# A change to a kernel

A Trainium2 kernel in raw Bass. Each change is traced through the code before it is run; then its result is given, and at the end why.

## The inputs

From the reference program:

~~~python
D_MODEL = 1024
BATCH = 1
SEQ = 128
DEPTH = 2
DEC_BATCH = 1
DEC_SEQ = 128
PAST_LEN = 128
GRID_W = 64
ROPE_BASE = 10000.0
HEAD_DIM = 64
A_HEADS = 6
A_KV_HEADS = 2
A_GROUP = A_HEADS // A_KV_HEADS
WINDOW = 128
WBLK = 128
B_HEADS = 4
NA_KH = 8
NA_KW = 16
C_HEADS = 6
C_Q_RANK = 256
C_KV_RANK = 128
C_NOPE = 64
C_ROPE = 32
C_V = 64
MIX_W = (A_HEADS + B_HEADS + C_HEADS) * HEAD_DIM
IN_WIDTHS = (A_HEADS * HEAD_DIM, A_KV_HEADS * HEAD_DIM, A_KV_HEADS * HEAD_DIM,
             B_HEADS * HEAD_DIM, B_HEADS * HEAD_DIM, B_HEADS * HEAD_DIM,
             C_Q_RANK, C_KV_RANK, C_ROPE)
IN_COLS = sum(IN_WIDTHS)
HEAD_SCALE = HEAD_DIM ** -0.5
C_SCALE = (C_NOPE + C_ROPE) ** -0.5
QBLK = 128
N_EXPERTS = 64
TOP_K = 6
MOE_GROUPS = 8
MOE_TOPK_GROUPS = 4
D_EXPERT = 256
D_SHARED = 256
ROUTED_SCALE = 2.5
MOE_BLK = 128
NEG = -1e30
EPS = 1e-6
kernel_name = "hybrid_dit_prefix_step"
~~~

The reference program's inputs, by name, type and shape:

~~~text
x_prompt: float32 [1, 128, 1024]
x_sample: float32 [1, 128, 1024]
cache_a_k: float32 [1, 2, 128, 2, 64]
cache_a_v: float32 [1, 2, 128, 2, 64]
cache_b_k: float32 [1, 2, 128, 4, 64]
cache_b_v: float32 [1, 2, 128, 4, 64]
cache_c_kv: float32 [1, 2, 128, 128]
cache_c_krope: float32 [1, 2, 128, 32]
c: float32 [1, 1024]
c_ctx: float32 [1024]
norm1_g: float32 [2, 1024]
norm2_g: float32 [2, 1024]
w_ada: float32 [2, 1024, 6144]
b_ada: float32 [2, 6144]
w_in: float32 [2, 1024, 1824]
a_sink: float32 [2, 6]
b_rpb: float32 [2, 4, 15, 31]
c_q_norm_g: float32 [2, 256]
c_w_uq: float32 [2, 256, 576]
c_kv_norm_g: float32 [2, 128]
c_w_ukv: float32 [2, 128, 768]
w_out: float32 [2, 1024, 1024]
router_w: float32 [2, 1024, 64]
router_bias: float32 [2, 64]
exp_w_gate: float32 [2, 64, 1024, 256]
exp_w_up: float32 [2, 64, 1024, 256]
exp_w_down: float32 [2, 64, 256, 1024]
sh_w_gate: float32 [2, 1024, 256]
sh_w_up: float32 [2, 1024, 256]
sh_w_down: float32 [2, 256, 1024]
final_norm_g: float32 [1024]
~~~

## The kernel

This version passes the check below. Parts that the changes do not touch are left out, as marked.

~~~python
from contextlib import ExitStack
import numpy as np
import concourse.bass as bass
from concourse import mybir
F32 = mybir.dt.float32
BF16 = mybir.dt.bfloat16
I32 = mybir.dt.int32
ALU = mybir.AluOpType
ACT = mybir.ActivationFunctionType
AX = mybir.AxisListType
P = 128
DEPTH, D, T = 2, 1024, 128
KD = D // P
NG = 2
# ... lines 15 to 21 left out
O_QA, O_KA, O_VA, O_QB, O_KB, O_VB, O_CQ, O_CKV, O_KR, IN_COLS = OFF
NZ = IN_COLS // 4
HEAD_SCALE = HD ** -0.5
C_SCALE = CD ** -0.5
# ... lines 26 to 29 left out
E, TOP_K, GROUPS, TOP_G, DE = 64, 6, 8, 4, 256
PER = E // GROUPS
ROUTED_SCALE = 2.5
XU = 32
NU = E + XU + 2
FEW = {"S": 1, "D": 2, "Q": 4}
# ... lines 36 to 39 left out
LOOP = 10
SHARED = (6, 8, 9)
PLAN = 2
# ... lines 43 to 59 left out
    for i, (kind, u) in enumerate(ORDER):
# ... lines 61 to 73 left out
    place, before, holds = [], [], {}
# ... lines 75 to 127 left out
    for kind, u in ORDER:
# ... lines 129 to 133 left out
def backbone(nc, I, consts, skew, rows, O):
    y_prompt, y_sample, new_ak, new_av, new_bk, new_bv, new_ckv, new_kr = O
    ctx = ExitStack()
    with ctx:
# ... lines 138 to 151 left out
        def sem(name):
            return ctx.enter_context(nc.semaphore(name))
        ring_buf = sb("ring", [P, NSLOT * SLOT])
        ring = ring_buf[:].rearrange("p (q w) -> p q w", q=NSLOT)
        xt = sb("xt", [P, KD, NG * T])
# ... lines 157 to 161 left out
        h2 = attn[:, 0:NG * D].rearrange("p (t d) -> p t d", t=NG)
# ... lines 163 to 167 left out
        csilu = sb("csilu", [P, KD, 32])
        ada_sb = sb("ada_sb", [P, 512])
        ctanh = sb("ctanh", [P, NG, KD])
# ... lines 171 to 173 left out
        ms = sb("ms", [P, NG])
        parts = sb("parts", [P, NG, 2])
        rs = sb("rs", [P, NG])
        rdiag = sb("rdiag", [P, NG, T])
        shr = sb("shr", [P, NG * E])
# ... lines 179 to 187 left out
        st = sb("st", [P, 4])
# ... lines 189 to 218 left out
        lg = score_view([NG, E])
        mask = shr[:].rearrange("p (t e) -> p t e", t=NG)
# ... lines 221 to 233 left out
        inr = count_view([E], XU)
# ... lines 235 to 240 left out
        key = list_view([3], E)
        kdiag = list_view([E], E)
        cmpk = list_view([E], E)
        place = list_view([2], E)
        ohr = list_view([E], E)
# ... lines 246 to 256 left out
        sa = moe_view([512])
        ysb = moe_view([D])
        sht = moe_view([2, NG * T])
        shift_rows = kt_buf[:, KEYT * KH * T - NG * D:]
        x1g = kt_buf[:, 0:KD * NG * T].rearrange("p (c n) -> p c n", c=KD)
        last_gains = heads[:, 0:D]
        root = rdiag
# ... lines 264 to 266 left out
        ps = ctx.enter_context(nc.psum_tensor("ps", [P, 8, 512], F32))
        ident = tbl[:, C_ID:C_ID + P]
        xview = ps[:, 0:4, :].rearrange("p b (c n) -> p (b c) n", c=2)
# ... lines 270 to 295 left out
        s_const = sem("s_const")
        s_x = sem("s_x")
        s_vec, s_more_vec = sem("s_vec"), sem("s_more_vec")
        s_small, s_gain, s_router = sem("s_small"), sem("s_gain"), sem("s_router")
        s_skew, s_bias = sem("s_skew"), sem("s_bias")
        s_shift = sem("s_shift")
        s_ring = [sem(f"s_ring{q}") for q in range(NSLOT)]
# ... lines 303 to 322 stand in the diff
            p = PLACE_OF[n]
            return (behind[l] * SLOT // CHUNK + p) % RCH if p < RCH else p
# ... lines 325 to 333 left out
        def down_of(c):
            return chunk(c).rearrange("p (k d) -> p k d", k=2)
# ... lines 336 to 342 left out
        def load_of(part, i, e):
            return LOADS.index((part, i, e))
# ... lines 345 to 400 left out
        def copy_set(eng, n, on_act):
            kind, i = head_sets[n]
            bank = (n + 2) % 6
            scale = 1.0
# ... lines 405 to 411 left out
            else:
                d, at = (P, i) if kind == "q" else (CD, PAIRS + i)
                scale = HEAD_SCALE if kind == "q" else C_SCALE
# ... lines 415 to 422 left out
        def _(sp):
# ... lines 424 to 469 left out
            for l in range(DEPTH):
# ... lines 471 to 522 left out
                        attention_loads(l)
                        router_loads(l)
                def load(part, e, c, there):
# ... lines 526 to 534 stand in the diff
                    for g, name in enumerate(("sh_w_gate", "sh_w_up")):
                        sp.dma_start(sh_gate_up[:, g], I[name][l].rearrange("(k p) f -> p k f", p=P)
                                     ).then_inc(s_shared, 16)
                for n in range(AHEAD):
# ... lines 539 to 544 left out
                    if p in (0, 3):
                        before = es[p // 3 - NSLOT]
                        sp.wait_ge(S["ada_mm"] if before[0] == "ada" else S["win_mm"],
# ... lines 548 to 550 left out
                    if p == 6:
                        sp.wait_ge(S["y_mm"], KD * (l + 1))
                    if p == WIDE_C:
                        sp.wait_ge(S["ssq"], 2 * l + 1)
# ... lines 555 to 561 left out
                for i, (kind, u) in enumerate(ORDER):
# ... lines 563 to 579 left out
                    if i == DOWN_LOAD:
# ... lines 581 to 583 left out
                        sp.dma_start(sh_down, I["sh_w_down"][l].rearrange("(k p) d -> p k d", p=P)).then_inc(s_shared, 16)
                    ids = []
                    waited = None
                    for part in PARTS:
                        halved = part == "down" and i == STEPS - 1
                        n = load_of(part, i, 0)
                        for e in range(FEW[kind]):
                            if BEFORE[n + e] is not None:
# ... lines 592 to 594 left out
                                    settle()
                                    waited = (part_b, step_b)
                            c = chunk_of(l, n + e)
# ... lines 598 to 609 stand in the diff
                sp.dma_start(y_prompt[0][:, h * 512:(h + 1) * 512], wide[:, 0, h * 512:(h + 1) * 512]).then_inc(s_y, 16)
                sp.wait_ge(S["fin_a"], h + 1)
                sp.dma_start(y_sample[0][:, h * 512:(h + 1) * 512], wide[:, 1, h * 512:(h + 1) * 512]).then_inc(s_y, 16)
# ... lines 613 to 615 left out
        def _(pool):
# ... lines 617 to 626 left out
            pool.memset(csilu[:], 0.0).then_inc(s_set, 1)
# ... lines 628 to 643 left out
                pool.tensor_tensor(rs[:], ms[:], mhalf[:, 0:NG], ALU.pow).then_inc(S["rs"], 1)
# ... lines 645 to 674 left out
                pool.tensor_tensor(rs[:], ms[:], mhalf[:, 0:NG], ALU.pow).then_inc(S["rs"], 1)
# ... lines 676 to 679 left out
            pool.tensor_tensor(rs[:], ms[:], mhalf[:, 0:NG], ALU.pow).then_inc(S["rs"], 1)
        @block.tensor
        def _(pe):
# ... lines 683 to 798 left out
            for l in range(DEPTH):
# ... lines 800 to 1018 left out
                for t in range(NG):
                    for c in range(KD):
                        pe.matmul(ps[:, 2 + 2 * t + c // 4, (c % 4) * P:(c % 4 + 1) * P], x1g[:, c, t * T:(t + 1) * T],
                                  ident, start=(c % 4 == 0), stop=False, is_transpose=True, skip_group_check=True)
                pe.wait_ge(s_shift, 32 * (l + 1))
                for t in range(NG):
                    pe.wait_ge(S["root"], 2 * l + t + 1)
                    for h in range(2):
                        last = pe.matmul(ps[:, 2 + 2 * t + h, :], root[:, t, :],
                                         shift_rows.rearrange("p (c g n) -> p g c n", c=KD, g=NG)[:, t, 4 * h:4 * h + 4, :],
                                         start=False, stop=True, skip_group_check=True)
                    last.then_inc(S["h2_s"], 1)
                unread(1, 1, 1)
                pe.wait_ge(S["mask"], l + 1)
                pe.matmul(ps[:, 6, 0:E], tbl[:, C_UP:C_UP + P], mask[:, 0, :], start=True, stop=True)
                pe.matmul(ps[:, 6, E:2 * E], tbl[:, C_UP:C_UP + P], mask[:, 1, :], start=True, stop=False)
                pe.matmul(ps[:, 6, E:2 * E], ones[:], mask[:, 0, :], start=False, stop=True)\
                    .then_inc(S["pos_mm"], 1)
                for i in range(NG):
# ... lines 1038 to 1050 stand in the diff
                        last = pe.transpose(ps[0:E, 6, i * T:(i + 1) * T], src, ident)
                    last.then_inc(S["exp_t"], 1)
                def slots_by_unit():
                    pe.wait_ge(S["exp_c"], l + 1)
                    for i in range(4):
                        last = pe.matmul(ps[:, 7, i * E:(i + 1) * E], by_expert[:, i * T:(i + 1) * T], ohr[:],
                                         start=True, stop=True)
                    last.then_inc(S["unit_mm"], 1)
                def shared_gate_up(t):
                    pe.wait_ge(s_shared, 48 * l + 48)
                    pe.wait_ge(S["htn"], l + 1)
# ... lines 1062 to 1075 left out
                def count_units():
                    pe.wait_ge(S["nb"], l + 1)
                    pe.matmul(ps[0:XU, 7, 128:128 + 2 * E], nbb[:, 0:XU], tbl[0:E, C_CUM:C_CUM + 2 * E],
                              start=True, stop=True).then_inc(S["cum_mm"], 1)
                def units_by_expert():
                    pe.wait_ge(S["inr"], l + 1)
                    pe.transpose(ps[0:E, 7, 0:XU], inr[:], ident[0:XU, 0:XU]).then_inc(S["one_t"], 1)
# ... lines 1083 to 1090 left out
                def gather(G):
                    pe.wait_ge(S["sel"], G + 1)
                    yield
                    for b in range(2):
                        for c in range(4 * b, 4 * b + 4):
                            for t in range(NG):
                                last = pe.matmul(ps[:, 4 + b, (c % 4) * P:(c % 4 + 1) * P],
                                                 h2[:, t, c * P:(c + 1) * P], pick[:, t, :],
                                                 start=(t == 0), stop=(t == NG - 1))
                        last.then_inc(S["ga" if b == 0 else "gb"], 1)
# ... lines 1101 to 1106 stand in the diff
                                n = load_of(part, i, e)
# ... lines 1108 to 1123 stand in the diff
                    for part, signal, b in (("gate", "gl", 6), ("up", "gu", 7)):
                        if end and b == 7:
                            add_step_before()
                            for _ in range(WARM_LAST):
                                pe.matmul(ps[:, 7, :], ident, tbl[:, 0:512], start=True, stop=True)
# ... lines 1129 to 1138 left out
                        if b == 7 and i == PLAN + 1:
                            pe.wait_ge(S["inr"], l + 1)
# ... lines 1141 to 1151 left out
                        last.then_inc(S[signal], 1)
# ... lines 1153 to 1160 left out
                    pe.wait_ge(S["sw"], G + 1)
                    pe.wait_ge(S["a"], J + 1)
                    for t in range(NG):
                        pe.transpose(ps[:, 7, t * T:(t + 1) * T], pickw[:, t, :], ident)
                    for c in range(2):
                        last = pe.transpose(ps[:, 7, 256 + c * P:256 + (c + 1) * P], act_[:, 0, c:DE:2], ident)
                    last.then_inc(S["tt"], 1)
                    if i == 0:
                        slots_by_expert()
                    if not end:
# ... lines 1171 to 1205 stand in the diff
                next(g)
                next(g)
                order_experts()
# ... lines 1209 to 1218 left out
                pe.wait_ge(S["xga"], done + (LOOP + l + 1))
                pe.wait_ge(S["xgb"], done + (LOOP + l + 1))
                pe.wait_ge(S["ya"], done + LOOP)
                pe.wait_ge(S["yb"], done + LOOP)
# ... lines 1223 to 1227 left out
            for i in range(4):
# ... lines 1229 to 1233 left out
                last.then_inc(S["x2_t"], 1)
        @block.scalar
        def _(act):
# ... lines 1237 to 1241 left out
            def squares(stream, at):
                for i in range(4):
                    act.wait_ge(stream, at + i + 1)
                    act.activation(wide[:].rearrange("p a b -> p (a b)")[:, i * 512:(i + 1) * 512],
                                   xt[:].rearrange("p a b -> p (a b)")[:, i * 512:(i + 1) * 512],
                                   ACT.Square).then_inc(S["sq"], 1)
            act.dma_start(ident, consts[:, C_ID:C_ID + P]).then_inc(s_const, 16)
            act.dma_start(vec_rows[V_C:V_C + KD, 0, :], I["c_ctx"].rearrange("(r p) -> r p", p=P)).then_inc(s_const, 16)
            act.dma_start(vec_rows[V_C + KD:V_B, 0, :], I["c"][0].rearrange("(r p) -> r p", p=P)).then_inc(s_const, 16)
            act.dma_start(vec_rows[V_B:V_N1, 0, :], I["b_ada"][0].rearrange("(r p) -> r p", p=P)).then_inc(s_vec, 16)
# ... lines 1252 to 1262 stand in the diff
            act.dma_start(tbl[:, 0:C_ID], consts[:, 0:C_ID]).then_inc(s_const, 16)
            act.dma_start(tbl[:, C_ID + P:], consts[:, C_ID + P:]).then_inc(s_const, 16)
            done = xdone = 0
            for l in range(DEPTH):
                mod = modl[:, l]
                if l:
                    squares(S["x2"], 4 * (l - 1))
                act.wait_ge(S["hn"], 2 * l + 1)
                act.wait_ge(S["mod"], 2 * l + 1)
                for c in range(4, KD):
                    for g in range(NG):
                        last = act.activation(ht[:, c, g * T:(g + 1) * T], ht[:, c, g * T:(g + 1) * T], ACT.Identity,
                                              scale=gs1[:, c, g:g + 1], bias=mod[:, c, g:g + 1])
                last.then_inc(S["ht_a"], 1)
                act.wait_ge(S["zl_mm"], l + 1)
                for t in range(NG):
                    act.activation(wide[:, t, 0:CQ], ps[:, 4 * t + 3, O_CQ - 3 * NZ:O_CKV - 3 * NZ], ACT.Square,
                                   accum_out=st[:, t:t + 1])
# ... lines 1281 to 1316 left out
                def key_copy(n):
                    act.wait_ge(S["p_t"], NSG * l + n + 1)
                    if n >= 2:
                        act.wait_ge(S["pv"], NPAIR * l + n // 2)
                    act.activation(pt[:, n % 2, :], ps[:, P_BANK[n % 2], :], ACT.Copy).then_inc(S["pt_c"], 1)
                probs(0)
                for n in range(NSG):
                    if n + 1 < NSG:
                        probs(n + 1)
                    if n == 0:
                        act.wait_ge(S["row_t"], l + 1)
                        act.activation(row16, ps[0:16, 6, 0:P], ACT.Copy)
                        for g in range(NG):
                            last = act.activation(row2[:, g * E:(g + 1) * E], ps[0:NG, 6, P:P + E], ACT.Copy,
                                                  scale=ident[0:NG, g:g + 1])
                        last.then_inc(S["row_c"], 1)
                    key_copy(n)
                for c in range(KD):
                    act.wait_ge(S["x1"], KD * l + c + 1)
                    o = (c % 4) * 256
# ... lines 1337 to 1343 stand in the diff
                act.wait_ge(s_out, 96 * (l + 1))
                for t in range(NG):
                    act.wait_ge(S["h2_s"], 2 * l + t + 1)
                    act.activation(h2[:, t, :].rearrange("p (b c a) -> p c a b", b=KD, c=KD),
                                   ps[:, 2 + 2 * t:4 + 2 * t, :].rearrange("p h (c a b) -> p (h c) a b", c=KD // 2, b=KD),
                                   ACT.Copy, scale=rs[:, t:t + 1]).then_inc(S["h2"], 1)
                def copy_second(G):
                    act.wait_ge(S["gb"], G + 1)
                    act.activation(xg[:, 4:8, :].rearrange("p a b -> p (a b)"), ps[:, 5, :], ACT.Copy)\
                        .then_inc(S["xgb"], 1)
                def step(J, G, shared=None, end=False):
                    act.wait_ge(S["gl"], J + 1)
                    if shared is not None:
                        act.wait_ge(S["sh_a"], 2 * l + shared + 1)
                    act.activation(th[:], ps[:, 6, 0:DE], ACT.Tanh, scale=0.5).then_inc(S["th"], 1)
                    act.wait_ge(S["tt"], J + 1)
                    act.activation(sa[:], ps[:, 7, :], ACT.Copy).then_inc(S["sa"], 1)
                    if not end:
                        copy_second(G + 1)
                    if shared is not None:
                        act.wait_ge(S["sh_t"], 2 * l + shared + 1)
# ... lines 1365 to 1370 stand in the diff
                def shared_tanh(t):
                    act.wait_ge(S["sh_mm"], 2 * l + t + 1)
                    act.activation(th[:], ps[:, 7, 0:DE], ACT.Tanh, scale=0.5).then_inc(S["sh_th"], 1)
# ... lines 1374 to 1389 left out
                step(done + (STEPS - 1), done + (STEPS + l), end=True)
                done = done + STEPS
            for h in range(2):
# ... lines 1393 to 1399 stand in the diff
                act.activation(wide[:, 1, h * 512:(h + 1) * 512], wide[:, 1, h * 512:(h + 1) * 512], ACT.Copy,
                               scale=rs[:, 1:2]).then_inc(S["fin_a"], 1)
        @block.vector
        def _(dve):
# ... lines 1404 to 1408 left out
            def mean_square(n, b):
                dve.wait_ge(S["ssq"], n - 1)
                dve.tensor_scalar(ms[:], ps[:, b, 0:4].rearrange("p (g c) -> p g c", g=NG)[:, :, 0], 1.0 / D, EPS,
                                  ALU.mult, ALU.add).then_inc(S["ms"], 1)
            def diagonals(n):
                dve.wait_ge(S["rs"], n)
                for g in range(NG):
                    last = dve.tensor_scalar(rdiag[:, g, :], ident, rs[:, g:g + 1], None, ALU.mult)
                last.then_inc(S["rdiag"], 1)
            def shape(chunks, gs, shift, mod):
                for c in chunks:
                    for g in range(NG):
                        last = dve.tensor_scalar(ht[:, c, g * T:(g + 1) * T], ht[:, c, g * T:(g + 1) * T],
                                                 gs[:, c, g:g + 1], mod[:, shift + c, g:g + 1], ALU.mult, ALU.add)
                return last
# ... lines 1424 to 1437 stand in the diff
            diagonals(1)
            dve.wait_ge(S["open_t"], COLS_TURNED)
            then(dve.tensor_copy(colsl[:], ps[:, 4, 0:DEPTH * P].rearrange("p (l r) -> p l r", l=DEPTH)[:, :, 0:V_ROWS]))
            dve.wait_ge(S["rs_mm"], 1)
            dve.wait_ge(S["xt_c"], 2)
            normed(0, 4, 5)
            normed(4, KD, 5).then_inc(S["hn"], 1)
            def split_modulation(h):
                dve.wait_ge(S["half_mm"], 2 * h + 2)
                dve.tensor_copy(ada_sb[:, h * 256:(h + 1) * 256], ps[:, 7, h * 256:(h + 1) * 256]).then_inc(S["half_d"], 1)
                dve.wait_ge(S["open_t"], HALVES_TURNED + h)
                for s in range(2):
                    lo = KD * s + 4 * h
# ... lines 1451 to 1455 left out
                last.then_inc(S["half_d"], 1)
                dve.wait_ge(S["half_d"], 2 * h + 2)
# ... lines 1458 to 1469 left out
                    dve.tensor_tensor(ada_sb[:], ps[:, 7, :], ada_sb[:], ALU.add).then_inc(S["ada_c"], 1)
                else:
                    dve.tensor_copy(ada_sb[:], ps[:, 7, :]).then_inc(S["ada_c"], 1)
            def ada_add(n):
                al, third = (ada_late[0] + ada_late[1])[n]
                dve.wait_ge(S["ada_t"], n + 1)
                lo = 16 * third
# ... lines 1477 to 1486 left out
            for l in range(DEPTH):
                mod, cols = modl[:, l], colsl[:, l]
# ... lines 1489 to 1498 left out
                    dve.tensor_copy(ada_sb[:], ps[:, 7, :]).then_inc(S["ada_c"], 1)
# ... lines 1500 to 1506 left out
                def move_z(t, n):
# ... lines 1508 to 1510 left out
                    lo = O_KA if n == 0 else n * NZ
# ... lines 1512 to 1611 left out
                        dve.tensor_copy(shr[:], ps[:, 6, 2 * P:3 * P]).then_inc(S["shr"], 1)
# ... lines 1613 to 1627 left out
                for c in range(KD):
# ... lines 1629 to 1634 left out
                    last.then_inc(S["x1"], 1)
                    dve.wait_ge(S["x1"], KD * l + c + 1)
# ... lines 1637 to 1639 left out
                    last.then_inc(S["x1g"], 1)
                    if 1 <= c < KD - 1:
                        dve.wait_ge(S["sq"], (KD + 4) * l + c + 1)
                        if c > 1:
                            dve.wait_ge(S["acc"], (KD - 2) * l + c - 1)
                        o = (c % 4) * 256
                        dve.tensor_tensor(wide[:, 0, 0:256], wide[:, 0, 0:256], wide[:, c // 4, o:o + 256], ALU.add)\
                            .then_inc(S["acc"], 1)
                mean_square(2 * l + 2, 0)
                dve.wait_ge(S["rs"], 2 * l + 2)
                dve.wait_ge(S["shr"], l + 1)
                dve.wait_ge(S["logit"], l + 1)
                for t in range(NG):
                    last = dve.scalar_tensor_tensor(lg[:, t, :], ps[:, 1, t * E:(t + 1) * E], rs[:, t:t + 1],
# ... lines 1654 to 1660 stand in the diff
                    for g in range(GROUPS):
                        last = dve.max(top8[:, t, g, :], selv[:, t, g * PER:(g + 1) * PER])
                then(last)
# ... lines 1664 to 1683 left out
                dve.tensor_scalar(mask[:], repl[:], 2.0 * NEG, None, ALU.is_lt).then_inc(S["mask"], 1)
# ... lines 1685 to 1708 left out
                def weigh(kind, u, G):
                    few, w = FEW[kind], SLOTS[kind]
                    at = wu[:, :, bass.ds(u, few)] if not isinstance(u, int) else wu[:, :, u:u + few]
                    dve.wait_ge(S["sel"], G + 1)
# ... lines 1713 to 1719 left out
                                             ALU.mult, ALU.mult)
                then(last)
                dve.wait_ge(S["cnt_mm"], l + 1)
# ... lines 1723 to 1744 stand in the diff
                then(dve.tensor_scalar(cnt[:], tbl[0:E, C_OVER:C_OVER + 4], cap_e[:, 1:2], None, ALU.is_lt))
                then(dve.tensor_reduce(key[:, 1:2], cnt[:], AX.X, ALU.add))
                dve.tensor_scalar(nbb[:], ones[0:E, :], key[:, 1:2], None, ALU.mult).then_inc(S["nb"], 1)
                def slots_by_expert():
                    dve.wait_ge(S["exp_t"], l + 1)
                    dve.tensor_copy(by_expert[:], ps[0:E, 6, :]).then_inc(S["exp_c"], 1)
                def slots_by_unit():
                    dve.wait_ge(S["unit_mm"], l + 1)
# ... lines 1753 to 1755 left out
                    dve.wait_ge(S["exp_c"], l + 1)
                    dve.tensor_scalar(beyond[:], by_expert[:, 0:2 * T], cap_e[:, 0:1], None, ALU.subtract)
                    dve.wait_ge(S["units"], l + 1)
                def count_units():
                    dve.wait_ge(S["cum_mm"], l + 1)
# ... lines 1761 to 1772 left out
                    dve.tensor_scalar(diag[:, XU:2 * XU], ident[0:XU, 0:XU], uv[:, 3:4], None, ALU.mult)\
                        .then_inc(S["inr"], 1)
# ... lines 1775 to 1782 left out
                def slots_beyond():
# ... lines 1784 to 1786 left out
                        dve.tensor_tensor(posu[:, t, E:E + XU], ps[:, 7, 256 + t * XU:256 + (t + 1) * XU],
                                          urow[:, 0:XU], ALU.subtract)
                        dve.tensor_copy(wu[:, t, E:E + XU], ps[:, 7, 256 + (2 + t) * XU:256 + (3 + t) * XU])
# ... lines 1790 to 1795 stand in the diff
                        dve.wait_ge(S["sw"], G + 1)
                        choose(kind, u)
                    dve.wait_ge(S["th"], J + 1)
                    dve.scalar_tensor_tensor(a1[:], th[:], 1.0, ps[:, 6, 0:DE], ALU.add, ALU.mult).then_inc(S["cval"], 1)
                    dve.wait_ge(S["cval"], J + 1)
                    dve.wait_ge(S["gu"], J + 1)
                    dve.tensor_tensor(act_[:, 0, :], a1[:], ps[:, 7, 0:DE], ALU.mult).then_inc(S["a"], 1)
                    if kind is not None:
                        copy_first(G + 1)
                    dve.wait_ge(S["tt"], J + 1)
                    if kind is not None:
                        weigh(kind, u, G + 1)
# ... lines 1808 to 1813 stand in the diff
                    if i == PLAN:
                        count_units()
                    if i == PLAN + 1:
                        units_by_expert()
                    if i == PLAN + 2:
                        slots_beyond()
                        diagonals(2 * l + 2)
                    if i == SHARED[0] - 1:
                        dve.wait_ge(S["rs_mm"], 2 * l + 2)
# ... lines 1823 to 1825 left out
                        shape(range(KD), gs2, 24, mod).then_inc(S["htn"], 1)
# ... lines 1827 to 1834 left out
                G = done + (LOOP + l + 1)
                dve.wait_ge(S["gb"], G)
                dve.wait_ge(S["sw"], G)
                choose(*ORDER[LOOP])
                weigh(*ORDER[LOOP], G)
                copy_first(G)
                for i in range(LOOP, STEPS - 1):
# ... lines 1842 to 1866 stand in the diff
            dve.wait_ge(S["rs"], 2 * DEPTH + 1)
            dve.wait_ge(S["x2g"], 4)
            for h in range(2):
                dve.tensor_scalar(wide[:, 0, h * 512:(h + 1) * 512], wide[:, 0, h * 512:(h + 1) * 512], rs[:, 0:1], None,
                                  ALU.mult).then_inc(S["x2g"], 1)
_INS = ["x_prompt", "x_sample", "cache_a_k", "cache_a_v", "cache_b_k", "cache_b_v", "cache_c_kv", "cache_c_krope",
        "c", "c_ctx", "norm1_g", "norm2_g", "w_ada", "b_ada", "w_in", "a_sink", "b_rpb", "c_q_norm_g", "c_w_uq",
        "c_kv_norm_g", "c_w_ukv", "w_out", "router_w", "router_bias", "exp_w_gate", "exp_w_up", "exp_w_down",
# ... lines 1875 to 1894 left out
~~~

## The check

Each version is built for the chip and then run in the instruction-level simulator with its race detector on. The run must end, and the outputs must be finite and agree with the reference within bounds. A version can fail by a data race, a semaphore race, a deadlock, NaN or inf, wrong values, a read of memory that it has not written, or a refusal by the build. The simulator fills memory that was never written with NaN and refuses most reads of bytes that still belong to an earlier tile.

## Change 1, to the kernel above

~~~diff
--- before.py
+++ after.py
@@ -303,20 +303,21 @@
         s_chunk = [sem(f"s_chunk{c}") for c in range(NCH + ONCE)]
         s_open = {ent: s_chunk[j] for j, ent in enumerate(opening)}
         s_xload = {part: sem(f"s_x_{part}") for part in PARTS}
-        s_shared, s_last = sem("s_shared"), sem("s_last")
+        s_shared = sem("s_shared")
+        s_last = [sem("s_last_half"), sem("s_last_third_quarter")]
         s_out, s_y = sem("s_out"), sem("s_y")
         s_sp = sem("s_sp")
         s_set = sem("s_set")
         s_dve, s_act = sem("s_dve"), sem("s_act")
-        names = ("open_t", "xt_c", "ctanh", "csilu", "half_mm", "half_d", "first_sq", "ada_mm", "ada_c", "ada_t", "ada_add", "win_mm", "mod", "sq", "ssq", "ms", "zl_mm", "rs", "rdiag", "rs_mm",
+        names = ("open_t", "xt_c", "tanh", "csilu", "half_mm", "half_d", "ada_mm", "ada_c", "ada_t", "ada_add", "win_mm", "mod", "sq", "ssq", "ms", "zl_mm", "rs", "rdiag", "rs_mm",
                  "hn", "ht_d", "ht_a", "z_mm", "z_d", "z_a", "stat_d", "stat_a", "stat_r", "lat_d", "kcq_t",
                  "kcq_c", "qkv_mm", "qc_c", "v_mm", "v_c", "kn_mm", "kn_c", "rope", "qk_t", "qk_d", "qk_a", "s_mm", "nmax", "prob", "norm", "p_t", "pt_c",
-                 "pv", "ot_d", "y_mm", "x1", "x1g", "root", "h2_s", "h2", "acc", "row_t", "row_c", "shr_mm", "shr", "logit", "lg", "rtanh",
-                 "mask", "pos_mm", "cnt_mm", "key", "key_mm", "ohr", "exp_t", "exp_c", "xid_mm", "unit_mm", "nb", "cum_mm", "inr",
+                 "pv", "ot_d", "y_mm", "x1", "x1g", "root", "h2_s", "h2", "acc", "row_t", "row_c", "shr_mm", "shr", "logit", "lg",
+                 "mask", "pos_mm", "cnt_mm", "listed", "list_mm", "exp_t", "exp_c", "unit_mm", "nb", "cum_mm", "inr",
                  "one_t", "oneh", "ext_mm", "plan", "more", "units", "sh_mm",
                  "sh_th", "sh_a", "sh_t", "sht_c", "sel", "sw", "ga", "gb", "xga", "xgb", "gl", "gu", "th", "a",
-                 "tt", "sa", "y0", "y1", "ya", "yb", "added", "x2",
-                 "htn", "x2_t", "x2_sq", "x2g", "fin_a", "cval")
+                 "tt", "sa", "y0", "y1", "ya", "yb", "y_third", "yc", "yd", "added", "x2",
+                 "htn", "x2_t", "sq_t", "x2g", "fin_a", "cval")
         S = {n: sem("s_" + n) for n in names}
         block = ctx.enter_context(nc.Block())
         def chunk_of(l, n):
@@ -526,9 +527,9 @@
                     sp.dma_start(chunk(c),
                                  I["exp_w_" + part][l, e, :, :].rearrange("(p k) n -> p (k n)", p=P)
                                  ).then_inc(there, 16)
-                def load_half(e, c, h, there):
-                    sp.dma_start(down_of(c)[:, :, h * 512:(h + 1) * 512],
-                                 I["exp_w_down"][l, e, :, h * 512:(h + 1) * 512].rearrange("(p k) n -> p k n", p=P)
+                def load_columns(e, c, lo, hi, there):
+                    sp.dma_start(down_of(c)[:, :, lo:hi],
+                                 I["exp_w_down"][l, e, :, lo:hi].rearrange("(p k) n -> p k n", p=P)
                                  ).then_inc(there, 16)
                 def attention_done():
                     sp.wait_ge(S["pv"], NPAIR * (l + 1))
@@ -598,12 +599,14 @@
                             if part == "gate":
                                 ids.append(sp.value_load(xexp[0:1, u + e:u + e + 1], min_val=0, max_val=E - 1))
                             if halved:
-                                load_half(ids[e], c, 0, s_last)
+                                load_columns(ids[e], c, 0, 512, s_last[0])
                             else:
                                 load(part, ids[e], c, s_chunk[c])
                         if halved:
                             for e in range(FEW[kind]):
-                                load_half(ids[e], chunk_of(l, n + e), 1, s_chunk[chunk_of(l, n + e)])
+                                load_columns(ids[e], chunk_of(l, n + e), 512, 768, s_last[1])
+                            for e in range(FEW[kind]):
+                                load_columns(ids[e], chunk_of(l, n + e), 768, 1024, s_chunk[chunk_of(l, n + e)])
                 done = done + STEPS
             for h in range(2):
                 sp.wait_ge(S["x2g"], 4 + h + 1)
@@ -1038,13 +1041,13 @@
                     last = pe.matmul(ps[0:E, 7, 0:2], mask[:, i, :], ones[:, 0:2], start=(i == 0), stop=(i == 1))
                 last.then_inc(S["cnt_mm"], 1)
                 def order_experts():
-                    pe.wait_ge(S["key"], l + 1)
+                    pe.wait_ge(S["listed"], 2 * l + 1)
                     pe.matmul(ps[0:E, 7, 64:128], ones[0:E, 0:E], kdiag[:], start=True, stop=True)\
-                        .then_inc(S["key_mm"], 1)
+                        .then_inc(S["list_mm"], 1)
                 def list_experts():
-                    pe.wait_ge(S["ohr"], l + 1)
+                    pe.wait_ge(S["listed"], 2 * l + 2)
                     pe.matmul(ps[0:1, 7, 128:128 + E], tbl[0:E, C_PART:C_PART + 1], ohr[:], start=True, stop=True)\
-                        .then_inc(S["xid_mm"], 1)
+                        .then_inc(S["list_mm"], 1)
                 def slots_by_expert():
                     for i in range(4):
                         src = (pos1 if i < 2 else we)[:, i % 2, :]
@@ -1101,6 +1104,7 @@
                         yield
                 def step(J, G, kind, i, extra=None, end=False):
                     w = SLOTS[kind]
+                    end_adds = False
                     def wait_for(part):
                         if extra is None:
                             for e in range(FEW[kind]):
@@ -1108,16 +1112,25 @@
                                 pe.wait_ge(s_chunk[chunk_of(l, n)], landed(l, n))
                         else:
                             pe.wait_ge(s_xload[part], (extra + 1) * 32)
-                    def add(b, of, signal=False):
-                        pe.wait_ge(S["ya" if b == 0 else "yb"], of)
-                        for c in range(4 * b, 4 * b + 4):
+                    def add(c0, c1):
+                        for c in range(c0, c1):
                             last = pe.matmul(xview[:, c, :], ysb[:, c * P:(c + 1) * P], sa[:, 0:NG * T],
                                              start=(i == 1 and c % 2 == 0), stop=True, skip_group_check=True)
-                            if signal and c % 2 == 1:
+                            if end_adds:
                                 last.then_inc(S["added"], 1)
                     def add_step_before():
-                        add(0, J)
-                        add(1, J)
+                        pe.wait_ge(S["ya"], J)
+                        add(0, 4)
+                        pe.wait_ge(S["yb"], J)
+                        add(4, 8)
+                    def down_columns(b, lo, hi):
+                        for k in range(2):
+                            for e in range(FEW[kind]):
+                                last = pe.matmul(ps[w * e:w * (e + 1), 4 + b, lo:hi],
+                                                 sa[:, 256 + k * P + w * e:256 + k * P + w * (e + 1)],
+                                                 down_of(chunk_of(l, load_of("down", i, e)))[:, k, b * 512 + lo:b * 512 + hi],
+                                                 start=(k == 0), stop=(k == 1))
+                        return last
                     pe.wait_ge(S["xga"], G + 1)
                     if i:
                         pe.wait_ge(S["xgb"], G + 1)
@@ -1171,35 +1184,38 @@
                         next(g)
                     pe.wait_ge(S["sa"], J + 1)
                     if end:
-                        pe.wait_ge(s_last, 16 * FEW[kind] * (l + 1))
-                    else:
+                        end_adds = True
+                        pe.wait_ge(s_last[0], 16 * FEW[kind] * (l + 1))
+                        down_columns(0, 0, 512).then_inc(S["y0"], 1)
+                        pe.wait_ge(S["ya"], J + 1)
+                        add(0, 2)
+                        pe.wait_ge(S["yb"], J + 1)
+                        add(2, 4)
+                        pe.wait_ge(s_last[1], 16 * FEW[kind] * (l + 1))
+                        down_columns(1, 0, 256).then_inc(S["y_third"], 1)
                         wait_for("down")
+                        down_columns(1, 256, 512).then_inc(S["y1"], 1)
+                        pe.wait_ge(S["yc"], l + 1)
+                        add(4, 6)
+                        pe.wait_ge(S["yd"], l + 1)
+                        add(6, 8)
+                        return
+                    wait_for("down")
                     for b in range(2):
-                        if not end:
-                            pe.wait_ge(S["xga" if b == 0 else "xgb"], G + 2)
-                        if end and b == 1:
-                            wait_for("down")
-                        for k in range(2):
-                            for e in range(FEW[kind]):
-                                last = pe.matmul(ps[w * e:w * (e + 1), 4 + b, :],
-                                                 sa[:, 256 + k * P + w * e:256 + k * P + w * (e + 1)],
-                                                 down_of(chunk_of(l, load_of("down", i, e)))[:, k, b * 512:(b + 1) * 512],
-                                                 start=(k == 0), stop=(k == 1))
-                        last.then_inc(S["y0" if b == 0 else "y1"], 1)
-                        if b == 0 and i == 0:
+                        pe.wait_ge(S["xga" if b == 0 else "xgb"], G + 2)
+                        down_columns(b, 0, 512).then_inc(S["y0" if b == 0 else "y1"], 1)
+                        if b == 1 and i == 0:
                             slots_by_unit()
-                        if b == 0 and i == PLAN:
+                        if b == 1 and i == PLAN:
                             count_units()
-                        if b == 0 and i == PLAN + 1:
+                        if b == 1 and i == PLAN + 1:
                             units_by_expert()
-                        if b == 0 and i == PLAN + 2:
+                        if b == 1 and i == PLAN + 2:
                             slots_beyond()
                         if b == 0 and i == SHARED[0] - 1:
                             spread(2 * l + 2, 7)
                         if b == 0 and i in SHARED[0:2]:
                             shared_by_feature()
-                        if end:
-                            add(b, J + 1, signal=True)
                 unread(1, 1, 3)
                 pe.wait_ge(S["h2"], 2 * l + 2)
                 g = gather(done + l)
@@ -1252,11 +1268,11 @@
             act.dma_start(vec_rows[V_N1:V_N2, 0, :], I["norm1_g"][0].rearrange("(r p) -> r p", p=P)).then_inc(s_vec, 16)
             act.wait_ge(S["open_t"], VEC_TURNED)
             act.activation(ctanh[:].rearrange("p a b -> p (a b)"), ps[:, 6, 0:V_B], ACT.Tanh,
-                           scale=0.5).then_inc(S["ctanh"], 1)
+                           scale=0.5).then_inc(S["tanh"], 1)
             act.wait_ge(s_x, 32)
             for t in range(NG):
                 act.activation(ht[:].rearrange("p a b -> p (a b)")[:, t * D:(t + 1) * D], wide[:, t, :], ACT.Square,
-                               accum_out=st[:, t:t + 1]).then_inc(S["first_sq"], 1)
+                               accum_out=st[:, t:t + 1]).then_inc(S["sq_t"], 1)
             act.wait_ge(S["open_t"], X_TURNED + 1)
             act.activation(xt[:, 4:8, :], xview[:, 4:8, :], ACT.Copy).then_inc(S["xt_c"], 1)
             act.wait_ge(S["half_mm"], 3)
@@ -1337,7 +1353,7 @@
                     act.activation(wide[:, c // 4, o:o + 256], xt[:, c, :], ACT.Square).then_inc(S["sq"], 1)
                 act.wait_ge(S["lg"], 2 * l + 1)
                 act.activation(score[:].rearrange("p a b -> p (a b)"), lg[:].rearrange("p a b -> p (a b)"), ACT.Tanh,
-                               scale=0.5).then_inc(S["rtanh"], 1)
+                               scale=0.5).then_inc(S["tanh"], 1)
                 act.wait_ge(S["lg"], 2 * l + 2)
                 for t in range(NG):
                     act.activation(root[:, t, :], ident, ACT.Copy, scale=root_c[:, t:t + 1]).then_inc(S["root"], 1)
@@ -1365,6 +1381,12 @@
                         act.activation(sht[:, :, shared * T:(shared + 1) * T],
                                        ps[:, 7, 0:2 * T].rearrange("p (c n) -> p c n", c=2), ACT.Copy)\
                             .then_inc(S["sht_c"], 1)
+                    if end:
+                        act.wait_ge(S["y0"], J + 1)
+                        act.activation(ysb[:, 256:512], ps[:, 4, 256:512], ACT.Copy).then_inc(S["yb"], 1)
+                        act.wait_ge(S["y_third"], l + 1)
+                        act.activation(ysb[:, 512:768], ps[:, 5, 0:256], ACT.Copy).then_inc(S["yc"], 1)
+                        return
                     act.wait_ge(S["y1"], J + 1)
                     act.activation(ysb[:, 512:1024], ps[:, 5, :], ACT.Copy).then_inc(S["yb"], 1)
                 copy_second(done + l)
@@ -1393,7 +1415,7 @@
                 act.wait_ge(S["x2_t"], 2 * h + 2)
                 for t in range(NG):
                     act.activation(ht[:, 4 * h + 2 * t:4 * h + 2 * t + 2, :].rearrange("p a b -> p (a b)"),
-                                   ps[:, 4 + 2 * t + h, :], ACT.Square, accum_out=parts[:, t, h:h + 1])                        .then_inc(S["x2_sq"], 1)
+                                   ps[:, 4 + 2 * t + h, :], ACT.Square, accum_out=parts[:, t, h:h + 1])                        .then_inc(S["sq_t"], 1)
             act.wait_ge(S["rs"], 2 * DEPTH + 1)
             for h in range(2):
                 act.wait_ge(S["x2g"], 2 * h + 2)
@@ -1424,14 +1446,14 @@
             def normed(c0, c1, b):
                 rsb = ps[:, b, 256:512].unsqueeze(1).to_broadcast([P, c1 - c0, NG * T])
                 return dve.tensor_tensor(ht[:, c0:c1, :], xt[:, c0:c1, :], rsb, ALU.mult)
-            dve.wait_ge(S["ctanh"], 1)
+            dve.wait_ge(S["tanh"], 1)
             dve.wait_ge(s_set, 5)
             then(dve.scalar_tensor_tensor(ctanh[:].rearrange("p a b -> p (a b)"),
                                           ctanh[:].rearrange("p a b -> p (a b)"), 1.0,
                                           ps[:, 6, 0:V_B], ALU.add, ALU.mult))
             dve.tensor_scalar(csilu[:, :, 0:NG].rearrange("p k g -> p g k"), ctanh[:], 0.5, None, ALU.mult)\
                 .then_inc(S["csilu"], 1)
-            dve.wait_ge(S["first_sq"], 2)
+            dve.wait_ge(S["sq_t"], 2)
             dve.tensor_scalar(ms[:], st[:, 0:NG], 1.0 / D, EPS, ALU.mult, ALU.add).then_inc(S["ms"], 1)
             dve.wait_ge(S["open_t"], X_TURNED)
             dve.tensor_copy(xt[:, 0:4, :], xview[:, 0:4, :]).then_inc(S["xt_c"], 1)
@@ -1654,7 +1676,7 @@
                                                     shr[:, t * E:(t + 1) * E], ALU.mult, ALU.add)
                 last.then_inc(S["lg"], 1)
                 dve.tensor_tensor(root_c[:], ms[:], rs[:], ALU.mult).then_inc(S["lg"], 1)
-                dve.wait_ge(S["rtanh"], l + 1)
+                dve.wait_ge(S["tanh"], l + 2)
                 then(dve.tensor_scalar(score[:], score[:], 0.5, 0.5, ALU.mult, ALU.add))
                 then(dve.tensor_tensor(selv[:], score[:], rbias[:].unsqueeze(1).to_broadcast([P, NG, E]), ALU.add))
                 for t in range(NG):
@@ -1723,22 +1745,22 @@
                 dve.tensor_copy(key[:, 2:3], ps[0:E, 7, 0:1])
                 then(dve.tensor_scalar(key[:, 0:1], ps[0:E, 7, 0:1], float(E), tbl[0:E, C_KEY:C_KEY + 1],
                                        ALU.mult, ALU.add))
-                dve.tensor_scalar(kdiag[:], ident[0:E, 0:E], key[:, 0:1], None, ALU.mult).then_inc(S["key"], 1)
+                dve.tensor_scalar(kdiag[:], ident[0:E, 0:E], key[:, 0:1], None, ALU.mult).then_inc(S["listed"], 1)
                 dve.tensor_copy(wu[:, :, 0:STATIC], we[:, :, 0:STATIC])
-                dve.wait_ge(S["key_mm"], l + 1)
+                dve.wait_ge(S["list_mm"], 2 * l + 1)
                 then(dve.tensor_scalar(cmpk[:], ps[0:E, 7, 64:128], key[:, 0:1], None, ALU.is_gt))
                 then(dve.tensor_reduce(place[:, 0:1], cmpk[:], AX.X, ALU.add))
                 then(dve.tensor_scalar(place[:, 1:2], place[:, 0:1], 1.0, None, ALU.add))
                 dve.tensor_scalar(ohr[:], tbl[0:E, C_PLACE:C_PLACE + E], place[:, 1:2], None, ALU.is_equal)\
-                    .then_inc(S["ohr"], 1)
+                    .then_inc(S["listed"], 1)
                 def copy_first(G):
                     dve.wait_ge(S["ga"], G + 1)
                     dve.tensor_copy(xg[:, 0:4, :].rearrange("p a b -> p (a b)"), ps[:, 4, :]).then_inc(S["xga"], 1)
                 copy_first(done + l)
-                dve.wait_ge(S["xid_mm"], l + 1)
+                dve.wait_ge(S["list_mm"], 2 * l + 2)
                 dve.tensor_copy(xexp[:, 0:E], ps[0:1, 7, 128:128 + E]).then_inc(S["plan"], 1)
                 weigh(*ORDER[0], done + l)
-                dve.wait_ge(S["ohr"], l + 1)
+                dve.wait_ge(S["listed"], 2 * l + 2)
                 then(dve.tensor_tensor(cmpk[:], ohr[:], tbl[0:E, C_CAP:C_CAP + E], ALU.mult))
                 then(dve.tensor_reduce(cap_e[:, 0:1], cmpk[:], AX.X, ALU.add))
                 then(dve.tensor_tensor(cap_e[:, 1:2], key[:, 2:3], cap_e[:, 0:1], ALU.subtract))
@@ -1790,6 +1812,15 @@
                     dve.memset(posu[:, :, E + XU:NU], 0.0)
                     dve.memset(wu[:, :, E + XU:NU], 0.0)
                     dve.tensor_copy(xexp[:, E:E + XU], urow[0:1, XU:2 * XU]).then_inc(S["more"], 1)
+                def add_result(chunks):
+                    for c in chunks:
+                        dve.wait_ge(S["added"], KD * l + c + 1)
+                        for g in range(NG):
+                            last = dve.scalar_tensor_tensor(xt[:, c, g * T:(g + 1) * T], xview[:, c, g * T:(g + 1) * T],
+                                                            mod[:, 40 + c, g:g + 1], xt[:, c, g * T:(g + 1) * T],
+                                                            ALU.mult, ALU.add)
+                        if c % 2 == 1:
+                            last.then_inc(S["x2"], 1)
                 def step(J, G, i, kind=None, u=None):
                     if kind is not None:
                         dve.wait_ge(S["gb"], G + 1)
@@ -1808,6 +1839,13 @@
                     if i == 0:
                         slots_by_expert()
                     dve.wait_ge(S["y0"], J + 1)
+                    if kind is None:
+                        dve.tensor_copy(ysb[:, 0:256], ps[:, 4, 0:256]).then_inc(S["ya"], 1)
+                        add_result(range(4))
+                        dve.wait_ge(S["y1"], J + 1)
+                        dve.tensor_copy(ysb[:, 768:1024], ps[:, 5, 256:512]).then_inc(S["yd"], 1)
+                        add_result(range(4, KD))
+                        return
                     dve.tensor_copy(ysb[:, 0:512], ps[:, 4, :]).then_inc(S["ya"], 1)
                     if i == 0:
                         slots_by_unit()
@@ -1842,25 +1880,16 @@
                     step(done + i, done + (i + l + 1), i, *ORDER[i + 1])
                 step(done + (STEPS - 1), done + (STEPS + l), STEPS - 1)
                 done = done + STEPS
-                for c in range(KD):
-                    if c % 2 == 0:
-                        dve.wait_ge(S["added"], 4 * l + c // 2 + 1)
-                    for g in range(NG):
-                        last = dve.scalar_tensor_tensor(xt[:, c, g * T:(g + 1) * T], xview[:, c, g * T:(g + 1) * T],
-                                                        mod[:, 40 + c, g:g + 1], xt[:, c, g * T:(g + 1) * T],
-                                                        ALU.mult, ALU.add)
-                    if c % 2 == 1:
-                        last.then_inc(S["x2"], 1)
                 dve.wait_ge(S["x2"], 4 * l + 4)
             dve.wait_ge(s_more_vec, 16 * 7)
             def last_gain(t, h):
-                dve.wait_ge(S["x2_sq"], 2 * h + t + 1)
+                dve.wait_ge(S["sq_t"], NG + 2 * h + t + 1)
                 dve.tensor_tensor(wide[:, t, h * 512:(h + 1) * 512], ps[:, 4 + 2 * t + h, :],
                                   last_gains[:, h * 512:(h + 1) * 512], ALU.mult).then_inc(S["x2g"], 1)
             last_gain(0, 0)
             last_gain(1, 0)
             last_gain(0, 1)
-            dve.wait_ge(S["x2_sq"], 4)
+            dve.wait_ge(S["sq_t"], NG + 4)
             then(dve.tensor_reduce(ms[:], parts[:], AX.X, ALU.add))
             dve.tensor_scalar(ms[:], ms[:], 1.0 / D, EPS, ALU.mult, ALU.add).then_inc(S["ms"], 1)
             last_gain(1, 1)
~~~

### Trace

1. Hunks in order.
- Semaphores: `s_last` becomes two. `ctanh` and `rtanh` merge into `tanh`, `first_sq` and `x2_sq` into `sq_t`, `key` and `ohr` into `listed`, `key_mm` and `xid_mm` into `list_mm`. New: `y_third`, `yc`, `yd`.
- SP: `load_half` becomes `load_columns`. The last down load splits into 0:512 (`s_last[0]`), 512:768 (`s_last[1]`) and 768:1024 (`s_chunk`).
- PE: `order_experts` and `list_experts` use the merged counts.
- PE: `add(c0, c1)`, `end_adds`, `down_columns`; banks 0-3 (`xview`), 4, 5.
- PE: new `end` path. `slots_by_unit`, `count_units`, `units_by_expert` and `slots_beyond` move from `b == 0` to `b == 1` (bank 7).
- ACT: renames; the end path copies `ps[:, 4, 256:512]` (`yb`) and `ps[:, 5, 0:256]` (`yc`).
- DVE: renames; `add_result`; the end path copies `ps[:, 4, 0:256]` (`ya`) and `ps[:, 5, 256:512]` (`yd`); the old closing loop is removed.

2. Semaphore number. Eight names leave, four merged names and three new names arrive, and `s_last` adds one. The net change is zero, so no shortage arises.

3. Merged counts.
- `tanh`: ACT adds 1 at the opening and 1 per layer. DVE waits for 1, then `l + 2`, which is 2 and 3. Only ACT increments it.
- `sq_t`: 2 at the opening, 4 at the close. The waits `NG + 2 * h + t + 1` give 3, 4, 5, 6, and `NG + 4` gives 6, matching ACT's loop over h then t.
- `listed`: `kdiag` gives 2l+1, `ohr` gives 2l+2. Between them DVE waits `list_mm >= 2l+1`, which needs PE past `listed >= 2l+1`. The wait for 2l+1 can only be met by the `kdiag` increment.
- `list_mm`: the second increment follows `wait_ge(S["listed"], 2 * l + 2)`, which follows DVE's wait for the first. The counts are unambiguous.

4. Loads. With `FEW[kind]` experts, `s_last[0]` and `s_last[1]` each gain `16 * FEW[kind]` per layer, and PE waits for the full sum `16 * FEW[kind] * (l + 1)`. Each `s_chunk[c]` still gains 16 for this load, so `landed` (left out) sees the same count. The three column ranges are disjoint and cover 1024.

5. End path counts. With J the last step of a layer, `y0`, `y1`, `ya` and `yb` each still gain one, so `done + LOOP` style waits keep their values. `y_third`, `yc` and `yd` gain one per layer against `l + 1`. `end_adds` is read by the closure at call time: it is False during `add_step_before()` and True afterwards, so `added` gains 2+2+2+2 = 8 = `KD` per layer. `add_result` waits `8l + c + 1`: 1 to 8, then 9 to 16. `x2` still gains 4.

6. Deadlock? PE: `y0`, wait `ya`, add 0-1, wait `yb`, add 2-3, `y_third`, `y1`, wait `yc`, add 4-5, wait `yd`, add 6-7. DVE: wait `y0`, `ya`, `added` 1 to 4, wait `y1`, `yd`, `added` 5 to 8. ACT: wait `y0`, `yb`, wait `y_third`, `yc`. Every wait has its increment earlier in the chain, so there is no cycle.

7. Bank 4 in the end path. DVE runs `dve.wait_ge(S["y0"], J + 1)` then `dve.tensor_copy(ysb[:, 0:256], ps[:, 4, 0:256])`. ACT runs `act.wait_ge(S["y0"], J + 1)` then `act.activation(ysb[:, 256:512], ps[:, 4, 256:512], ACT.Copy)`. Does anything order the two? Both are released by the same increment of `y0`, and neither waits on `ya` or `yb`. All 128 partitions are read by both. The Trainium skill, "PSUM — Partial Sum Buffer", states that a ScalarE read and a VectorE read on one bank and quadrant collide, at disjoint columns too, and that colliding reads return wrong data. Before the change DVE took bank 4 whole and ACT bank 5 whole. This is an unordered pair on one bank, met at the last step of layer 0.

8. Bank 5 in the end path. PE: `down_columns(1, 0, 256).then_inc(S["y_third"], 1)`, `wait_for("down")`, `down_columns(1, 256, 512)`. ACT: `act.wait_ge(S["y_third"], l + 1)` then reads `ps[:, 5, 0:256]`. PE's wait on `yc` stands after the second `down_columns`, not before it. So PE writes columns 256:512 of bank 5 while ACT may read columns 0:256 of it. The output partitions `w * e:w * (e + 1)` lie inside ACT's 128. A write and a read share bank and quadrant with no semaphore between them. DVE's `ps[:, 5, 256:512]` read after `y1` is likewise unordered with ACT's read. The second `start=(k == 0)` clears bits only, and the first group has closed by then, so the sums themselves are sound.

9. Banks of `xview`. `xview = ps[:, 0:4, :].rearrange("p b (c n) -> p (b c) n", c=2)` places chunks 2b and 2b+1 in bank b. The old code signalled `added` only at `c % 2 == 1`, after both chunks of a bank. Now `if end_adds: last.then_inc(S["added"], 1)` fires for each c. For c = 0, DVE waits `added >= 1` and reads `xview[:, 0, ...]` in bank 0, while PE's matmul for c = 1 writes bank 0 with no wait in between. The same holds for c = 2/3, 4/5 and 6/7 in banks 1, 2 and 3. The guard by bank that the passing code kept is gone, and the overlap is nearly certain since the two matmuls are back to back.

10. `ysb` writes in the end step. ACT writes `ysb[:, 256:512]` after `y0 >= J+1`. The earlier readers are the matmuls of `add_step_before()`, issued before `down_columns(0, 0, 512)`. The Trainium skill, "TensorE: Matmul & The Clock Gate", states that matmuls start and end in program order, so `y0` covers them. `ysb[:, 512:768]` and `ysb[:, 768:1024]` follow `y_third` and `y1` in the same way. Each `add` reads 256 columns after its own signal: `ya`, `yb`, `yc`, `yd`. Closed.

11. Moves to `b == 1`. `slots_by_unit` writes bank 7 after `y1` is issued; DVE waits `unit_mm` after `ya`, and PE waits only `exp_c`, given earlier in DVE's step. `count_units` needs `nb`, `units_by_expert` needs `inr` from step PLAN; both precede. ACT's read of bank 7 ended at `sa`, which PE awaited. The guards of the next bank 7 write are mostly left out; the printed `if b == 7 and i == PLAN + 1: pe.wait_ge(S["inr"], l + 1)` is unaffected. Nothing printed breaks here.

12. Removed DVE loop. Its `added` waits reappear in `add_result`, and `dve.wait_ge(S["x2"], 4 * l + 4)` stays after the step.

13. Weighing. Counts, loads and SBUF accesses close, and no deadlock or build refusal shows. Three PSUM bank conflicts remain, all in the last step of layer 0. First in order is DVE and ACT reading bank 4 after the same `y0` increment, next DVE reading bank 0 while PE writes chunk 1, then ACT reading bank 5 while PE writes its upper half. None has an ordering semaphore on any schedule. The columns are disjoint in every case, so the failure rests on the bank rule. The forecast is a data race reported as a PSUM bank conflict.

Verdict before the run: it fails with a data race (chance of passing: 12 in 100).

### Result

The version failed with a data race.

~~~text
PsumBankConflict: PSUM bank conflict (core 0): Activation READ(ps) and the earlier DVE READ(ps) both use PSUM bank 4, partitions 0-31, and nothing orders them: the earlier instruction is DVE instruction #423 and engine Activation is only synchronized with DVE instructions through #422.
Prior Instruction I-10668 : DVE TensorCopy wait:S[s_y0]>=R[DVE_tmp_10635] out=[dt.float32@kt_buf_set+3072:[[4608, 128], [1, 256]]] in=[dt.float32@ps_set+2048:[[4096, 128], [1, 256]]]  update:S[s_ya]++1
Current Instruction I-9431 : ACT Activation wait:S[s_y0]>=R[Activation_tmp_9424] out=[dt.float32@kt_buf_set+3328:[[4608, 128], [1, 256]]] in=[dt.float32@ps_set+2304:[[4096, 128], [1, 256]], 0, 1, 0] func=ActivationFunctionType.Copy  update:S[s_yb]++1
~~~

## Trying a fix

Step 7 found it: the message's DVE TensorCopy, DVE instruction #423, and the Activation copy both wait only for s_y0, and Activation is synchronized with DVE only through #422. Bank 4, partitions 0-31, is theirs. Steps 8 and 9 name the same slip in banks 5 and 0-3.

~~~diff
--- before.py
+++ after.py
@@ -1195,6 +1195,6 @@
                         down_columns(1, 0, 256).then_inc(S["y_third"], 1)
                         wait_for("down")
+                        pe.wait_ge(S["yc"], l + 1)
                         down_columns(1, 256, 512).then_inc(S["y1"], 1)
-                        pe.wait_ge(S["yc"], l + 1)
                         add(4, 6)
                         pe.wait_ge(S["yd"], l + 1)
@@ -1383,5 +1383,5 @@
                             .then_inc(S["sht_c"], 1)
                     if end:
-                        act.wait_ge(S["y0"], J + 1)
+                        act.wait_ge(S["ya"], J + 1)
                         act.activation(ysb[:, 256:512], ps[:, 4, 256:512], ACT.Copy).then_inc(S["yb"], 1)
                         act.wait_ge(S["y_third"], l + 1)
@@ -1815,5 +1815,5 @@
                 def add_result(chunks):
                     for c in chunks:
-                        dve.wait_ge(S["added"], KD * l + c + 1)
+                        dve.wait_ge(S["added"], KD * l + 2 * (c // 2) + 2)
                         for g in range(NG):
                             last = dve.scalar_tensor_tensor(xt[:, c, g * T:(g + 1) * T], xview[:, c, g * T:(g + 1) * T],
~~~

ACT reads bank 4 only after DVE's `ya`. PE writes the upper half of bank 5 only after ACT's `yc`, so DVE's read after `y1` is ordered too. DVE reads each `xview` bank after both its chunks. All counts stay, and the new waits point to earlier work: `y0`, `ya`, `yb`, `y_third`, `yc`, `y1`, `yd`, without a cycle. A second fault in left-out lines, likely around the moved bank 7 helpers, is the remaining risk. Chance of passing: 83 in 100.

The patched version passed the check.

The run confirms that the three edits together pass the check; the patched version was not run on a chip. The `ya` wait cures the reported fault and gives up the overlap of the two bank 4 copies. The `yc` and `added` edits, never run alone, are not shown necessary by a run, though by the printed code the pairs of steps 8 and 9 are unordered without them; they give up overlap between ACT's bank 5 copy and the last PE quarter, and DVE's start after a single chunk.

## Why change 1 failed

In the passing kernel DVE copied all of bank 4 and ACT all of bank 5 in this step, which kept the two copies apart. The rule comes from the Trainium skill, "PSUM — Partial Sum Buffer": two engines may not touch one bank and quadrant at once, two reads included. It says that a chip raises a collision error and that colliding reads mostly return wrong data.

The trace in hindsight. Step 7 decided it and named the reported pair. The faults of steps 8 and 9 were not reported by any run. The patched version orders both places, but no run tested either edit alone, so "nearly certain" in step 9 remains an argument from the code. Step 13 miscounts: it speaks of three conflicts, all in layer 0, but steps 8 and 9 also name the DVE and ACT reads of bank 5 and the pairs in banks 1 to 3, and the same end path runs in both layers. Step 4 rested on the left-out `landed`, and step 11 on left-out guards of bank 7. The patch touches neither place, and the passing run raised nothing against them in the simulator.

To carry over. When the evacuation of a PSUM result is split between VectorE and ScalarE, or signalled in finer pieces, compute the bank of each piece. Any two of TensorE, VectorE and ScalarE must be on different banks (or quadrants), whatever their columns, or a semaphore has to order them. One increment that releases both does not order them, nor does an increment given before TensorE writes on in the same bank.
